# A change to a kernel

A Trainium2 kernel in raw Bass. Each change is traced through the code before it is run; then its result is given, and at the end why.

## The inputs

From the reference program:

~~~python
D_MODEL = 2048
BATCH = 1
SEQ = 256
DEPTH = 1
CHUNK = 64
N_META = 16
CONV_WIDTH = D_MODEL // 2
CONV_GROUPS = 8
CONV_KERNEL = 31
HEAD_DIM = 128
N_DELTA_HEADS = (D_MODEL // 2) // HEAD_DIM
DELTA_WIDTH = N_DELTA_HEADS * HEAD_DIM
SHORT_CONV = 4
MIX_WIDTH = CONV_WIDTH + DELTA_WIDTH
N_GROUPS = 4
EXPERTS_PER_GROUP = 8
N_EXPERTS = N_GROUPS * EXPERTS_PER_GROUP
TOP_K = 2
D_EXPERT = 512
EPS = 1e-6
IN_COLS = 2 * CONV_WIDTH + 4 * DELTA_WIDTH + 2 * N_DELTA_HEADS
kernel_name = 'hybrid_conformer_deltanet_hmoe'
_drawn_inputs = setup_inputs
def setup_inputs(seed: int = 0) -> dict:
    key = jax.random.key(seed)
    ks = jax.random.split(key, 24)
    f32 = jnp.float32
    def nrm(k, shape, scale):
        return jax.random.normal(k, shape, f32) * scale
    dt = jnp.exp(jax.random.uniform(ks[9], (DEPTH, N_DELTA_HEADS), f32, math.log(1e-3), math.log(1e-1)))
    return {
        'x': nrm(ks[0], (BATCH, SEQ, D_MODEL), 1.0),
        'meta': nrm(ks[1], (N_META, D_MODEL), 1.0),
        'attn_norm': 1.0 + nrm(ks[2], (DEPTH, D_MODEL), 0.02),
        'w_in': nrm(ks[3], (DEPTH, D_MODEL, IN_COLS), D_MODEL ** -0.5),
        'conv_dw_w': nrm(ks[4], (DEPTH, CONV_KERNEL, CONV_WIDTH), CONV_KERNEL ** -0.5),
        'conv_dw_b': nrm(ks[5], (DEPTH, CONV_WIDTH), 0.02),
        'conv_ln_g': 1.0 + nrm(ks[6], (DEPTH, CONV_WIDTH), 0.02),
        'conv_ln_b': nrm(ks[7], (DEPTH, CONV_WIDTH), 0.02),
        'short_conv_w': nrm(ks[8], (DEPTH, SHORT_CONV, 3 * DELTA_WIDTH), SHORT_CONV ** -0.5),
        'a_log': jnp.log(jax.random.uniform(ks[10], (DEPTH, N_DELTA_HEADS), f32, 1.0, 16.0)),
        'dt_bias': dt + jnp.log(-jnp.expm1(-dt)),
        'delta_norm_g': 1.0 + nrm(ks[11], (DEPTH, HEAD_DIM), 0.02),
        'w_out': nrm(ks[12], (DEPTH, MIX_WIDTH, D_MODEL), MIX_WIDTH ** -0.5),
        'ffn_norm': 1.0 + nrm(ks[13], (DEPTH, D_MODEL), 0.02),
        'w_group': nrm(ks[14], (DEPTH, D_MODEL, N_GROUPS), D_MODEL ** -0.5),
        'b_group': nrm(ks[15], (DEPTH, N_GROUPS), 0.01),
        'w_router': nrm(ks[16], (DEPTH, D_MODEL, N_EXPERTS), D_MODEL ** -0.5),
        'b_router': nrm(ks[17], (DEPTH, N_EXPERTS), 0.01),
        'w_gate': nrm(ks[18], (DEPTH, N_EXPERTS, D_MODEL, D_EXPERT), D_MODEL ** -0.5),
        'w_up': nrm(ks[19], (DEPTH, N_EXPERTS, D_MODEL, D_EXPERT), D_MODEL ** -0.5),
        'w_down': nrm(ks[20], (DEPTH, N_EXPERTS, D_EXPERT, D_MODEL), D_EXPERT ** -0.5),
        'final_norm': 1.0 + nrm(ks[21], (D_MODEL,), 0.02),
    }
def setup_inputs(seed=0):
    import zlib
    import numpy as np
    out = dict(_drawn_inputs(seed))
    spreads = {}
    factors = {'attn_norm': 3.403,
     'conv_ln_g': 12.531,
     'conv_ln_b': 24.536,
     'delta_norm_g': 3.714,
     'ffn_norm': 2.875,
     'b_group': 177.141,
     'b_router': 5.294,
     'final_norm': 21.144,
     'conv_dw_b': 3.368}
    for name, (base, spread) in spreads.items():
        noise = np.random.default_rng([zlib.crc32(name.encode()), seed]).standard_normal(out[name].shape)
        drawn = base * np.exp(spread * noise) if base else spread * noise
        out[name] = jnp.asarray(drawn.astype(out[name].dtype))
    for name, factor in factors.items():
        out[name] = (out[name] * factor).astype(out[name].dtype)
    return out
~~~

## The kernel

This version passes the check below. Parts that the changes do not touch are left out, as marked.

~~~python
from contextlib import ExitStack
import concourse.bass as bass
import numpy as np
from concourse import mybir
F32 = mybir.dt.float32
I32 = mybir.dt.int32
U32 = mybir.dt.uint32
ALU = mybir.AluOpType
ACT = mybir.ActivationFunctionType
AX = mybir.AxisListType.X
P = 128
D = 2048
KD = D // P
META = 16
SEQ = 256
TT = SEQ // P
T = META + SEQ
# ... lines 18 to 29 left out
EPS = 1e-6
# ... lines 31 to 43 left out
def shape_constants():
# ... lines 45 to 56 left out
    for n, b in enumerate(LEVELS):
# ... lines 58 to 61 left out
def delta_events(engine, c):
# ... lines 63 to 67 left out
    if engine == "dve":
        return ["turn", "decay"] + (["att"] if c else []) + ["lvl0", "rhs"] + [h[1] for h in halves] + ["apply"] + \
            (["scale", "back"] if c else [])
# ... lines 71 to 89 left out
def tile_order():
    tiles, b = [], 0
    while b < len(BLOCKS):
        kind, first = BLOCKS[b]
        if kind == "b":
            tiles += [(k, first + j, b + i, j) for two in ((0, 1), (2, 3)) for i, k in enumerate("ba") for j in two]
# ... lines 96 to 103 left out
TILES = tile_order()
LAST_C = [max(n for n, tl in enumerate(TILES) if tl[0] == "c" and tl[1] % 8 // 4 == hh) for hh in range(2)]
LAST_V = [max(n for n, tl in enumerate(TILES) if tl[0] == "c" and tl[1] // 4 == 4 + hh) for hh in range(2)]
C_ORDER = [tl[1] for tl in TILES if tl[0] == "c"]
TILES_THROUGH = [1 + max(n for n, tl in enumerate(TILES) if tl[2] == b) for b in range(len(BLOCKS))]
# ... lines 109 to 113 left out
N_FIRST, N_ROWS, N_LATER = 2, 8, 10
PAUSE_AFTER = [{"turn": 1}] + [{"turn": 1, "decay": 1, "a1": 1, "apply": 1}] * 2
def step_slots():
    slots = [False] * (4 * len(TILES))
# ... lines 118 to 122 left out
                slots[q] = True
            q += 1 + PAUSE_AFTER[c].get(event, 0)
    return [slots[i:i + 4] for i in range(0, len(slots), 4)]
STEP_SLOTS = step_slots()
FIRST_STEP = LAST_V[0] + 2
def unused(kind, channel):
# ... lines 129 to 135 stand in the diff
DOWN_BANKS, LAST_DOWN_BANKS = (3, 4), (5, 6)
TAPS_BEFORE = 11
TAPS_BETWEEN = 2
def hybrid_kernel(nc, x, meta, attn_norm, w_in, conv_dw_w, conv_dw_b, conv_ln_g, conv_ln_b, short_conv_w,
                  a_log, dt_bias, delta_norm_g, w_out, ffn_norm, w_group, b_group, w_router, b_router,
                  w_gate, w_up, w_down, final_norm, cst_in, masks_in, out):
    with ExitStack() as ctx:
        def sb(name, cols, dt=F32):
            return ctx.enter_context(nc.sbuf_tensor(name, [P, cols], dt))
        def sem(name):
            return ctx.enter_context(nc.semaphore(name))
        ring = sb("ring", SLOTS * SLOT)
        region_h = sb("region_h", 4096)
        region_u = sb("region_u", KD * T)
        region_qy = sb("region_qy", QKV * (T + 3) + 8 * (HISTORY + T))
        region_s = sb("region_s", 1536)
        region_m = sb("region_m", 4096 + 4 * T + BANK)
# ... lines 153 to 156 left out
        w_ba = sb("w_ba", KD * 16 + 16)
        w_rt = sb("w_rt", KD * 36 + CAP - 36)
        g_ffn_pm = sb("g_ffn_pm", KD)
# ... lines 160 to 162 left out
        small = sb("small", 416)
        rounds_i = sb("rounds_i", 2, I32)
        idx_u = sb("idx_u", 32, U32)
        banks = [ctx.enter_context(nc.psum_tensor(f"bank{i}", [P, BANK], F32))[:, :] for i in range(8)]
        slot = [ring[:, SLOT * s:SLOT * (s + 1)] for s in range(SLOTS)]
        region_q, region_y = region_qy[:, 0:QKV * (T + 3)], region_qy[:, QKV * (T + 3):]
        gate_e, conv_acc = region_m[:, 4096:4096 + 2 * T], region_m[:, 4096 + 2 * T:4096 + 4 * T]
        lmask1 = region_m[:, 4096 + 4 * T:]
        big = [ring[:, BIG * i:BIG * (i + 1)] for i in range(6)] + [region_qy[:, BIG * i:BIG * (i + 1)] for i in range(2)]
        half_a, half_b, down_w = [big[0:2], big[4:6]], big[2:4], big[6:8]
        ident, upper, lower = cst[:, C_ID:C_ID + P], cst[:, C_UP:C_UP + P], cst[:, C_LOW:C_LOW + P]
        supper, ones = cst[:, C_SUP:C_SUP + P], cst[:, C_ONE:C_ONE + P]
        mask3 = masks[:, :].rearrange("p (l n) -> p l n", n=P)
        g_attn, g_ffn, g_delta = cols[:, 0:16], cols[:, 16:32], cols[:, 32:33]
        short_w = cols[:, 57:153].rearrange("p (j c) -> p j c", c=QKV)
# ... lines 178 to 185 stand in the diff
        glu = region_y.rearrange("p (c t) -> p c t", t=HISTORY + T)
        mixT = region_m[:, 0:4096].rearrange("p (c t) -> p c t", t=SEQ)
        def temp(n, base=region_h):
            return base[:, BANK * n:BANK * (n + 1)].rearrange("p (h n) -> p h n", h=4)
        k_tok, r_tok, scratch, decay, att, ug, x_inv, y_inv = (temp(n) for n in range(8))
# ... lines 191 to 194 left out
        h_res = region_h[:, :].rearrange("p (t n) -> p t n", t=TT)
        un = region_u[:, 0:4096].rearrange("p (t n) -> p t n", t=TT)
# ... lines 197 to 199 left out
        baT = region_s[:, 0:T]
# ... lines 201 to 203 left out
        logits_tok = [banks[2][:, SEQ + 36 * t:SEQ + 36 * (t + 1)] for t in range(TT)]
# ... lines 205 to 211 left out
        sel_g = region_m[:, 0:256].rearrange("p (t n) -> p t n", t=TT)
        sel_w = region_m[:, 256:512].rearrange("p (t n) -> p t n", t=TT)
        sel_wT = region_m[:, 512:768]
        fin_b = half_a[1][0][:, 0:D]
        junk2 = region_m[:, 768:2816]
        ssq = small[:, 0:3]
        rstd = small[:, 3:6]
        ba_tok = small[:, 8:56].rearrange("p (c n) -> p c n", c=3)
        beta = small[:, 56:80].rearrange("p (c n) -> p c n", c=3)
        gdec = small[:, 80:104].rearrange("p (c n) -> p c n", c=3)
        ta = small[:, 104:128].rearrange("p (c n) -> p c n", c=3)
        tb = small[:, 128:152].rearrange("p (c n) -> p c n", c=3)
        ea = small[:, 152:160]
        egs = small[:, 160:232].rearrange("p (c n) -> p c n", c=3)
        kk, rk, qq, rq = (small[:, 232 + 4 * i:236 + 4 * i] for i in range(4))
# ... lines 227 to 232 stand in the diff
        gi = small[:, 104:120].rearrange("p (t n) -> p t n", t=TT)
        gneg = small[:, 128:136].rearrange("p (t n) -> p t n", t=TT)
        gex = small[:, 136:144].rearrange("p (t n) -> p t n", t=TT)
        pg = small[:, 144:146]
        ngm = small[:, 146:148]
        es = small[:, 148:212].rearrange("p (t n) -> p t n", t=TT)
        ev = small[:, 212:228].rearrange("p (t n) -> p t n", t=TT)
        ei = small[:, 228:244].rearrange("p (t n) -> p t n", t=TT)
        dv = small[:, 244:246]
        ex = small[:, 246:248]
        w1 = small[:, 248:250]
        w2 = small[:, 250:252]
        oh1 = small[:, 252:316].rearrange("p (t n) -> p t n", t=TT)
        oh2 = small[:, 316:380].rearrange("p (t n) -> p t n", t=TT)
        cmx = small[:, 380:381]
        rnd = small[:, 381:384]
        ssh = small[:, 384:386]
        rsh = small[:, 386:388]
        idx3 = idx_u[:, :].rearrange("p (a t n) -> p a t n", a=2, t=TT)
        rank3 = masks[:, 0:TT * NE].rearrange("p (t n) -> p t n", t=TT)
        comb3 = masks[:, TT * NE:2 * TT * NE].rearrange("p (t n) -> p t n", t=TT)
        slot_full = [sem(f"slot_full{s}") for s in range(SLOTS)]
        slot_free = [sem(f"slot_free{s}") for s in range(SLOTS)]
        x_loaded0 = sem("x_loaded0")
        x_loaded1 = sem("x_loaded1")
        meta_loaded = sem("meta_loaded")
        first_loaded = sem("first_loaded")
# ... lines 260 to 265 left out
        rstd_ready = sem("rstd_ready")
# ... lines 267 to 269 left out
        b_full = sem("b_full")
        d_full = [[sem(f"d_full{x_}{i}") for i in range(2)] for x_ in range(2)]
        first_quarter = sem("first_quarter")
        b_half_free = sem("b_half_free")
        b_half_full = sem("b_half_full")
        a2_full = sem("a2_full")
# ... lines 276 to 283 stand in the diff
        ut_act = sem("ut_act")
        cols_turned = sem("cols_turned")
        cols_ready = sem("cols_ready")
        ba_done = sem("ba_done")
        ba_copied = sem("ba_copied")
        ba_turned = sem("ba_turned")
# ... lines 290 to 347 left out
        class Order:
            def __init__(self, eng, s):
                self.eng, self.s, self.n, self.base = eng, s, 0, 0
            def then(self, ins):
                ins.then_inc(self.s, 1)
                self.n += 1
                return ins
            def settle(self):
                self.eng.wait_ge(self.s, self.base + self.n)
        def b4(ap, n=P):
            return ap.unsqueeze(2).to_broadcast([ap.shape[0], 4, n])
        def m4(ap):
            return ap.unsqueeze(1).to_broadcast([ap.shape[0], 4, ap.shape[1]])
        bk = [b_[:, :].rearrange("p (h n) -> p h n", h=4) for b_ in banks]
        lnh = small[:, 388:389]
# ... lines 363 to 379 left out
        def _(sp):
            sp.dma_start(x_in[:, 0, :], x_v[:, 0, :]).then_inc(x_loaded0, 16)
            sp.dma_start(x_in[:, 1, :], x_v[:, 1, :]).then_inc(x_loaded1, 16)
# ... lines 383 to 452 left out
            def load_b_in_halves(u):
                for h in range(2):
# ... lines 455 to 458 left out
                    for v, view in enumerate((gate_v, up_v)):
                        sp.dma_start(half_b[v][:, 2048 * h:2048 * (h + 1)], view[u, 1][:, 2048 * h:2048 * (h + 1)]
                                     ).then_inc((b_half_full, b_full)[h], 16)
            def load_d(e, ahead, u):
                if isinstance(u, int) and u + ahead == 0:
                    sp.wait_ge(out_done, 4 * TT)
# ... lines 465 to 468 left out
            def load_last_d(u):
                sp.wait_ge(a_free, u + 1)
                sp.dma_start(half_a[0][1], down_v[NE - 1, 1]).then_inc(d_full[1][1], 16)
                for f, full in enumerate((d_full[1][0], last_quarter_full)):
# ... lines 473 to 489 left out
            for h in range(2):
                sp.wait_ge(first_quarter, h + 1)
                for v, view in enumerate((gate_v, up_v)):
# ... lines 493 to 495 left out
            for v, view in enumerate((gate_v, up_v)):
# ... lines 497 to 521 left out
            for n, i in enumerate(STORE_ORDER):
                if i in SCALED_BY_ACT:
                    sp.wait_ge(fin_scaled, SCALED_BY_ACT.index(i) + 1)
                else:
                    sp.wait_ge(fin_dve, [j for j in STORE_ORDER if j not in SCALED_BY_ACT].index(i) + 1)
                sp.dma_start(out_v[:, i // 4, column(i)], un[:, i // 4, column(i)]).then_inc(out_stored, 16)
            sp.wait_ge(out_stored, 16 * 4 * TT)
        @block.tensor
        def _(pe):
            mm, tr = nc.tensor.matmul, nc.tensor.transpose
            pe.wait_ge(warm_zeroed, 1)
            for _ in range(WARM):
# ... lines 534 to 552 stand in the diff
                tr(banks[7][:, 0:57], rows[0:57, 0:P], ident[0:57, 0:57])
                for i, (n, at) in enumerate(((96, 57), (124, 153), (124, 277))):
                    last = tr(banks[7][:, at:at + n], rows[0:n, P * (i + 1):P * (i + 2)], ident[0:n, 0:n])
                last.then_inc(cols_turned, 1)
            def gate_products():
                pe.wait_ge(later_loaded, 16 * N_LATER)
                pe.wait_ge(zeroed, 4)
                for k in range(KD):
                    side = 32 * (k % 4)
                    last = mm(banks[4][side:side + 32, 0:T], w_ba[:, 16 * k:16 * k + 32], uT[:, k, :],
                              start=k < 4, stop=k >= KD - 4)
                last.then_inc(ba_done, 1)
            def gate_turns():
                pe.wait_ge(ba_copied, 1)
                for c, (t0, m) in enumerate(CHUNKS):
                    last = mm(banks[5][0:m, 16 * c:16 * (c + 1)], baT[:, t0:t0 + m], fold4, start=True, stop=True)
                last.then_inc(ba_turned, 1)
            def decay_sums():
                pe.wait_ge(gate_dve, 6)
                for c, (t0, m) in enumerate(CHUNKS):
# ... lines 573 to 576 left out
                last.then_inc(gsum_done, 1)
            def project(n, b, j, width):
                if n >= 2:
                    pe.wait_ge((tile_read0, tile_read1)[n % 2], n // 2)
                for g in range(4):
                    s = 4 * (b % 3) + g
# ... lines 583 to 589 stand in the diff
                    for k in range(4):
                        last = mm(banks[n % 2][:, 0:width], slot[s][:, 512 * k + P * j:512 * k + P * (j + 1)],
                                  uT[:, 4 * g + k, T - width:T], start=g == k == 0, stop=g == k == 3)
                    if g == 3:
                        last.then_inc(tile_done, 1)
                    elif j == 3:
                        last.then_inc(slot_free[s], 1)
                    yield
            def delta():
                pe.wait_ge(gexp_ready, 9)
                prev = None
                for g in GROUPS:
# ... lines 602 to 609 left out
                    for j, h in heads:
                        tr(bk[2][0:m, j, :], k_(h), ident)
                        tr(bk[3][0:m, j, :], v_(h), ident)
                        if c:
                            tr(bk[4][0:m, j, :], q_(h), ident)
# ... lines 615 to 628 left out
                    for j, h in heads:
                        last = tr(bk[3][0:m, j, 0:m], lmask[0][0:m, j, 0:m], ident[0:m, 0:m])
# ... lines 631 to 637 left out
                    for v in range(1, n_levels(c)):
                        pe.wait_ge(delta_pool, POOL_AT[(g, f"mask{v}")])
                        pe.wait_ge(delta_dve, DVE_AT[(g, "lvl0" if v == 1 else f"b{v - 1}")])
                        for j, h in heads:
# ... lines 642 to 647 left out
                            else:
                                for b_, lo in zip(A_BANKS, HALVES):
# ... lines 650 to 654 left out
                        for j, h in heads:
# ... lines 656 to 663 left out
                            else:
                                for b_, lo in zip(Y_BANKS, HALVES):
                                    last = mm(bk[b_][lo, j, lo], x_inv[lo, j, lo], scratch[lo, j, lo], start=True, stop=True)
                                for b_, lo in zip(X_BANKS, HALVES[:1 if v == JOIN - 1 else 2]):
# ... lines 668 to 684 left out
                    if c:
                        pe.wait_ge(delta_dve, DVE_AT[(g, "scale")])
                        for j, h in heads:
                            last = tr(bk[3][:, j, :], o_tok[:, j, :], ident)
                        last.then_inc(delta_pe, 1)
# ... lines 690 to 700 stand in the diff
                if n == 2:
                    turn_rows()
                if n == 10:
                    gate_products()
                if n == 11:
# ... lines 706 to 708 left out
            for _ in steps:
                pass
            def project_out(t, chunks, quarters=range(4)):
                for n_k in chunks:
# ... lines 713 to 719 left out
                    for q in quarters:
                        last = mm(banks[4 * t + q], mixT[:, k, P * t:P * (t + 1)], w_slots[n_k][:, BANK * q:BANK * (q + 1)],
                                  start=n_k == 0, stop=n_k == KD - 1)
                        if n_k == KD - 1:
# ... lines 724 to 727 left out
            def router_turn(t, g):
# ... lines 729 to 732 left out
                for k in range(4):
                    last = tr(banks[g % 2][:, P * k:P * (k + 1)], h_res[:, t, P * (4 * g + k):P * (4 * g + k + 1)], ident)
                last.then_inc(un_turned, 1)
            def router_product(t, g):
# ... lines 737 to 742 left out
                for k in range(4):
                    n, side = 4 * g + k, CAP * (k % 2)
                    last = mm(banks[2][side:side + CAP, P * t:P * (t + 1)], w_rt[:, 36 * n:36 * n + CAP], uTf[g % 2][:, k, :],
                              start=n < 2, stop=n >= KD - 2)
# ... lines 747 to 758 left out
            for q, tile_read in enumerate((tile_read0, tile_read1)):
                pe.wait_ge(tile_read, len(TILES) // 2)
                for _ in project_out(0, range(4), (q,)):
                    pass
            pe.wait_ge(delta_dve, DVE_AT[(GROUPS[-1], "back")])
            for _ in project_out(0, range(4), (2, 3)):
                pass
# ... lines 766 to 768 left out
            for _ in project_out(0, range(4, SQUARES_AFTER)):
                pass
# ... lines 771 to 773 left out
            for _ in project_out(0, range(SQUARES_AFTER, KD)):
                pass
            pe.wait_ge(ln_act, 8)
            first_router = router_steps(0)
            for n_k, _ in enumerate(project_out(1, range(SLOTS))):
# ... lines 779 to 808 left out
            pe.wait_ge(h_ready, 4 * TT)
# ... lines 810 to 814 left out
            pe.wait_ge(route_dve, TT)
# ... lines 816 to 969 left out
        def _(act):
# ... lines 971 to 981 left out
            def rstd_of(i, m):
                own.then(act_fn(lnt[0:m, i:i + 1], ssq[0:m, i:i + 1], ACT.Ln, bias=EPS, scale=1.0 / D))
                own.settle()
                act_fn(rstd[0:m, i:i + 1], lnt[0:m, i:i + 1], ACT.Exp, scale=-0.5).then_inc(rstd_ready, 1)
            rows_of = ((ffn_norm, 16), (delta_norm_g, 32), (conv_dw_b, 33), (conv_ln_g, 41), (conv_ln_b, 49))
            act.dma_start(m_in, meta).then_inc(meta_loaded, 16)
            act.dma_start(ident, cst_in[:, 0:P]).then_inc(first_loaded, 16)
            act.dma_start(rows[0:16, 0:P], attn_norm[0].rearrange("(r n) -> r n", n=P)).then_inc(first_loaded, 16)
            for a, r in rows_of:
                act.dma_start(rows[r:r + a.shape[1] // P, 0:P], a[0].rearrange("(r n) -> r n", n=P)).then_inc(rows_loaded, 16)
            act.wait_ge(meta_loaded, 16)
# ... lines 993 to 1008 stand in the diff
                last.then_inc(ut_act, 1)
            def take_raw(n, i):
                act.wait_ge(tile_done, n + 1)
                if i == 0:
                    act.wait_ge(zeroed, 5)
                skip = unused("c", C_ORDER[i])
                act_fn(raw[:, C_ORDER[i], SHORT - 1 + skip:], banks[n % 2][:, 0:T - skip], ACT.Copy).then_inc(
                    (tile_read0, tile_read1)[n % 2], 1)
            def silu_raw(i):
                act.wait_ge(short_done, i + 1)
                t0 = META if C_ORDER[i] < NH else 0
                act_fn(raw[:, C_ORDER[i], SHORT - 1 + t0:], conv_acc[:, T * (i % 2) + t0:T * (i % 2 + 1)], ACT.Silu
                       ).then_inc(silu_done, 1)
            def gate_logits():
                ln_exp_table()
                act.wait_ge(gate_dve, 2)
                act_fn(tb[:, :, :], ta[:, :, :], ACT.Exp, scale=-1.0).then_inc(gate_act, 1)
                act_fn(beta[:, :, :], ba_tok[:, :, 0:NH], ACT.Exp, scale=-1.0).then_inc(gate_act, 1)
                act.wait_ge(later_loaded, 16 * N_LATER)
                act_fn(ea, alog_b[:, :], ACT.Exp).then_inc(gate_act, 1)
                act.wait_ge(gate_act, 1)
                act_fn(ta[:, :, :], tb[:, :, :], ACT.Ln, bias=1.0).then_inc(gate_act, 1)
            def decays():
                ln_exp_table()
                act.wait_ge(gsum_done, 1)
                for c, (_, m) in enumerate(CHUNKS):
                    for at, n_ in ((0, m), (8, m), (16, P)):
                        act_fn(egs[0:n_, c, at:at + 8], banks[6][0:n_, 24 * c + at:24 * c + at + 8], ACT.Exp
                               ).then_inc(gexp_ready, 1)
            def delta():
                for g in GROUPS:
# ... lines 1040 to 1042 left out
                    act_fn(k_tok[0:m], bk[2][0:m], ACT.Copy)
                    act_fn(r_tok[0:m], bk[3][0:m], ACT.Copy)
                    last = act_fn(scratch[0:m], bk[2][0:m], ACT.Square)
                    if c:
                        last = act_fn(x_inv[0:m], bk[4][0:m], ACT.Square)
# ... lines 1048 to 1051 left out
                    own.then(act_fn(lnt[0:m], kk[0:m], ACT.Ln, bias=EPS))
                    if c:
                        own.then(act_fn(lnq[0:m], qq[0:m], ACT.Ln, bias=EPS))
                    own.settle()
                    own.then(act_fn(rk[0:m], lnt[0:m], ACT.Exp, scale=-0.5))
                    if c:
                        own.then(act_fn(rq[0:m], lnq[0:m], ACT.Exp, scale=-0.5))
                        own.then(act_fn(rq2[0:m], lnq[0:m], ACT.Exp, scale=-1.0))
                    act.wait_ge(delta_pe, PE_AT[(g, "decay")])
                    act_fn(decay[0:m, :, 0:m], bk[6][0:m, :, 0:m], ACT.Exp).then_inc(delta_act, 1)
                    if c:
                        act_fn(att[0:m, :, 0:m], bk[7][0:m, :, 0:m], ACT.Exp).then_inc(delta_act, 1)
                    yield
                    yield
                    for v in range(1, n_levels(c)):
# ... lines 1067 to 1069 left out
                        if c == 0:
                            last = act_fn(scratch[0:m, :, 0:m], bk[3][0:m, :, 0:m], ACT.Copy)
                        elif v == JOIN:
                            last = act_fn(scratch[0:CAP, :, CAP:P], bk[3][0:CAP, :, CAP:P], ACT.Copy)
                        else:
                            for b_, lo in zip(A_BANKS, HALVES):
                                last = act_fn(scratch[lo, :, lo], bk[b_][lo, :, lo], ACT.Copy)
# ... lines 1077 to 1080 left out
                    act_fn(w_tok[0:m], bk[7][0:m], ACT.Copy).then_inc(delta_act, 1)
                    yield
                    if c:
                        ln_exp_table()
                        act.wait_ge(delta_dve, DVE_AT[(g, "apply")])
                        own.then(act_fn(lnt[0:m], oo[0:m], ACT.Ln, bias=EPS))
                        own.settle()
                        act_fn(ro[0:m], lnt[0:m], ACT.Exp, scale=-0.5).then_inc(delta_act, 1)
# ... lines 1089 to 1122 left out
            for i in range(4):
                act.wait_ge(ln_dve, i + 1)
                act_fn(ln_sq[i], mixT[:, 2 * i:2 * i + 2, :], ACT.Square).then_inc(ln_act, 1)
            for i in range(4):
                act.wait_ge(ln_pe, 5 + i)
                own.then(act_fn(ln_sq[i], banks[4 + i][:, :].rearrange("p (c n) -> p c n", c=2), ACT.Ln, bias=EPS,
                                scale=1.0 / P))
                own.settle()
                act_fn(ln_sq[i], ln_sq[i], ACT.Exp, scale=-0.5).then_inc(ln_act, 1)
# ... lines 1132 to 1136 left out
            for t in range(TT):
# ... lines 1138 to 1146 left out
                act_fn(rsh[:, t:t + 1], lnh, ACT.Exp, scale=-0.5).then_inc(h_rstd, 1)
                def normalise(g):
                    act_fn(un[:, t, BANK * g:BANK * (g + 1)].rearrange("p (k q) -> p k q", k=4),
                           h_res[:, t, :].rearrange("p (q k) -> p k q", k=KD)[:, 4 * g:4 * g + 4, :], ACT.Copy,
                           scale=rsh[:, t:t + 1]).then_inc(un_ready, 1)
                act.wait_ge(h_rstd, t + 1)
                act.wait_ge(logit_part, 4 * (t + 1))
                act_fn(lgT[:, P * t:P * (t + 1)], banks[2][:, P * t:P * (t + 1)], ACT.Copy).then_inc(logits_copied, 1)
# ... lines 1155 to 1157 left out
                act_fn(gex[:, t, :], g8[:, t, 0:NG], ACT.Exp, bias=ngm[:, t:t + 1], accum_out=pg[:, t:t + 1]
                       ).then_inc(route_act, 1)
                act.wait_ge(route_second, t + 1)
                act_fn(ex[:, t:t + 1], dv[:, t:t + 1], ACT.Exp).then_inc(route_act, 1)
# ... lines 1162 to 1166 left out
            def take_hidden(u, x_):
                act.wait_ge(hid_turned, u + 1)
                act_fn(hidT[:, x_], banks[2][:, 0:KF * CAP].rearrange("p (k n) -> p k n", k=KF), ACT.Copy
                       ).then_inc(hidt_ready, 1)
            def take_weights(p):
                act.wait_ge(selw_turned, p + 1)
                act_fn(sel_wT, banks[7][:, 0:SEQ], ACT.Copy).then_inc(selw_ready, 1)
            def take_y(u, x_, bank=DOWN_BANKS[1]):
                act.wait_ge(down_done, u + 1)
                for v in range(2):
                    c0 = 1024 * v + BANK
                    last = act_fn(ypair[CAP * x_:CAP * (x_ + 1), c0:c0 + BANK], banks[bank][CAP * v:CAP * (v + 1), :], ACT.Copy)
# ... lines 1179 to 1210 left out
            for t in range(TT):
                for q in range(4):
                    act.wait_ge(scatter_read, first_added + 4 * t + q)
                    v = column(q)
                    own.then(act_fn(junk2[:, v], h_res[:, t, v], ACT.Square, accum_out=ssp[:, q:q + 1]))
                own.settle()
                own.then(act_fn(ssq4, ssp, ACT.Copy, accum_out=ssh[:, t:t + 1]))
                own.settle()
                own.then(act_fn(lnh, ssh[:, t:t + 1], ACT.Ln, bias=EPS, scale=1.0 / D))
                own.settle()
                act_fn(rsh[:, t:t + 1], lnh, ACT.Exp, scale=-0.5).then_inc(fin_act, 1)
            act.wait_ge(fin_act, 2)
            for n, i in enumerate(SCALED_BY_ACT):
                act.wait_ge(fin_multiplied, n + 1)
                v = column(i)
                act_fn(un[:, 1, v], un[:, 1, v], ACT.Copy, scale=rsh[:, 1:2]).then_inc(fin_scaled, 1)
        @block.vector
        def _(dve):
            tt, ts, stt = dve.tensor_tensor, dve.tensor_scalar, dve.scalar_tensor_tensor
            own = Order(dve, order_dve)
# ... lines 1231 to 1262 stand in the diff
                dve.tensor_copy(cols[:, 57:153], banks[7][:, 57:153])
                dve.tensor_copy(cols[:, 153:401], banks[7][:, 153:401]).then_inc(cols_ready, 1)
                dve.wait_ge(cols_ready, 2)
            def gates():
                dve.wait_ge(ba_turned, 1)
                dve.wait_ge(zeroed, 5)
                dve.wait_ge(later_loaded, 16 * N_LATER)
                dve.tensor_copy(ba_tok[0:META, 0, :], banks[5][0:META, 0:16])
                step(dve.tensor_copy(ba_tok[:, 1:3, :], banks[5][:, 16:48].rearrange("p (c n) -> p c n", c=2)))
                dtb3 = dt_b[:, :].unsqueeze(1).to_broadcast([P, 3, NH])
                tt(tb[:, :, :], ba_tok[:, :, NH:], dtb3, ALU.add).then_inc(gate_dve, 1)
                dve.wait_ge(gate_dve, 1)
                stt(out=ta[:, :, :], in0=tb[:, :, :], scalar=-1.0, in1=tb[:, :, :], op0=ALU.mult, op1=ALU.max)
                ts(gdec[:, :, :], tb[:, :, :], 0.0, None, ALU.max).then_inc(gate_dve, 1)
                dve.wait_ge(gate_act, 4)
                tt(gdec[:, :, :], gdec[:, :, :], ta[:, :, :], ALU.add).then_inc(gate_dve, 1)
                dve.wait_ge(gate_dve, 3)
                stt(out=gdec[:, :, :], in0=gdec[:, :, :], scalar=-1.0, in1=ea.unsqueeze(1).to_broadcast([P, 3, NH]),
                    op0=ALU.mult, op1=ALU.mult).then_inc(gate_dve, 1)
                ts(beta[:, :, :], beta[:, :, :], 1.0, None, ALU.add).then_inc(gate_dve, 1)
                dve.wait_ge(gate_dve, 5)
                dve.reciprocal(beta[:, :, :], beta[:, :, :]).then_inc(gate_dve, 1)
            def short_conv(n, i):
                ch = C_ORDER[i]
                t0 = META if ch < NH else 0
                acc = conv_acc[:, T * (i % 2) + t0:T * (i % 2 + 1)]
# ... lines 1289 to 1291 left out
                step(ts(acc, raw[:, ch, t0:T], short_w[:, 0, ch:ch + 1], None, ALU.mult))
                for j in range(1, SHORT):
                    ins = stt(out=acc, in0=raw[:, ch, j + t0:j + T], scalar=short_w[:, j, ch:ch + 1], in1=acc,
                              op0=ALU.mult, op1=ALU.add)
                    if j < SHORT - 1:
                        step(ins)
                    else:
                        ins.then_inc(short_done, 1)
            def delta():
                dve.wait_ge(gexp_ready, 9)
                for g in GROUPS:
# ... lines 1303 to 1307 left out
                    tt(ug[0:m, :, 0:m], m4(upper[0:m, 0:m]), b4(gdec[0:m, c, hs4], m), ALU.mult)
                    dve.wait_ge(delta_act, ACT_AT[(g, "turn")])
                    last = dve.tensor_reduce(kk[0:m], scratch[0:m], AX, ALU.add)
                    if c:
                        last = dve.tensor_reduce(qq[0:m], x_inv[0:m], AX, ALU.add)
# ... lines 1313 to 1315 left out
                    own.then(tt(decay[0:m, :, 0:m], decay[0:m, :, 0:m], bk[5][0:m, :, 0:m], ALU.mult))
                    own.then(tt(coef_b[0:m], beta[0:m, c, hs4], rk[0:m], ALU.mult))
                    if c:
                        tt(coef_a[0:m], e_up, rk[0:m], ALU.mult)
                    own.settle()
                    step(tt(coef_s[0:m], coef_b[0:m], rk[0:m], ALU.mult))
                    tt(decay[0:m, :, 0:m], decay[0:m, :, 0:m], b4(coef_s[0:m], m), ALU.mult).then_inc(delta_dve, 1)
                    if c:
                        dve.wait_ge(delta_act, ACT_AT[(g, "att")])
                        tt(att[0:m, :, 0:m], att[0:m, :, 0:m], bk[2][0:m, :, 0:m], ALU.mult).then_inc(delta_dve, 1)
                    yield
                    dve.wait_ge(delta_pe, PE_AT[(g, "lvl0")])
                    tt(y_inv[0:m, :, 0:m], m4(ident[0:m, 0:m]), bk[3][0:m, :, 0:m], ALU.subtract)
                    tt(x_inv[0:m, :, 0:m], m4(ident[0:m, 0:m]), lmask[0][0:m, :, 0:m], ALU.subtract).then_inc(delta_dve, 1)
                    yield
                    if c:
                        step(tt(scratch[0:m], bk[5][0:m], b4(coef_a[0:m]), ALU.mult))
                        own.then(tt(r_tok[0:m], r_tok[0:m], scratch[0:m], ALU.subtract))
                        tt(o_tok[0:m], bk[2][0:m], b4(e_up), ALU.mult)
                        own.settle()
                    tt(r_tok[0:m], r_tok[0:m], b4(coef_b[0:m]), ALU.mult).then_inc(delta_dve, 1)
# ... lines 1337 to 1354 left out
                    if c:
# ... lines 1356 to 1361 left out
                        else:
                            dve.wait_ge(delta_pool, POOL_AT[(g, "fade")])
                            tt(state[:, hs4], state[:, hs4], bk[6], ALU.add).then_inc(delta_dve, 1)
                        dve.wait_ge(delta_act, ACT_AT[(g, "norm")])
                        step(stt(out=coef_o, in0=ro, scalar=HD ** -0.5, in1=rq, op0=ALU.mult, op1=ALU.mult))
                        tt(o_tok, o_tok, b4(coef_o), ALU.mult).then_inc(delta_dve, 1)
# ... lines 1368 to 1382 left out
            def conv():
                for j0 in range(0, 8, 2):
                    for tap in range(TAPS):
                        for j in (j0, j0 + 1):
# ... lines 1387 to 1390 left out
                            stt(out=acc, in0=glu[:, j, tap:tap + SEQ], scalar=dw_w[:, tap, j:j + 1],
                                in1=acc if tap else cols[:, 33 + j:34 + j].to_broadcast([P, SEQ]),
                                op0=ALU.mult, op1=ALU.add).then_inc(conv_tap, 1)
# ... lines 1394 to 1429 left out
            for n, (kind, j, _, _) in enumerate(TILES):
# ... lines 1431 to 1445 left out
                if n == 10:
                    dve.wait_ge(ba_done, 1)
                    dve.tensor_copy(baT, banks[4][:, 0:T]).then_inc(ba_copied, 1)
# ... lines 1449 to 1453 left out
            for i in range(4):
                pr = mixT[:, 2 * i:2 * i + 2, :]
                dve.wait_ge(ln_pe, i + 1)
                stt(out=pr, in0=banks[4 + i][:, :].rearrange("p (c n) -> p c n", c=2), scalar=-1.0 / P, in1=pr,
                    op0=ALU.mult, op1=ALU.add).then_inc(ln_dve, 1)
# ... lines 1459 to 1490 left out
            def exponents(t):
                ts(ngm[:, t:t + 1], gm8[:, t, 0:1], -1.0, None, ALU.mult).then_inc(route_first, 1)
                tt(dv[:, t:t + 1], ev[:, t, 1:2], ev[:, t, 0:1], ALU.subtract).then_inc(route_second, 1)
# ... lines 1494 to 1519 left out
            def add_out(t, q):
                dve.wait_ge(out_done, 4 * t + q + 1)
                v = h_res[:, t, BANK * q:BANK * (q + 1)]
                tt(v, v, banks[4 * t + q][:, :], ALU.add).then_inc(h_ready, 1)
            def take_turned(t, g):
# ... lines 1525 to 1528 left out
                tt(uTf[g % 2], bk[g % 2], b4(g_ffn[:, 4 * g:4 * g + 4]), ALU.mult).then_inc(utf_ready, 1)
# ... lines 1530 to 1575 left out
            def gated_hidden(u, x_):
# ... lines 1577 to 1579 left out
                tt(hid[CAP:P, :], hs[CAP:P, :], banks[x_][CAP:P, :], ALU.mult).then_inc(hid_ready, 1)
# ... lines 1581 to 1586 left out
            def add_block(i, sb):
                v = h_res[:, i // 4, column(i)]
                tt(v, v, banks[sb[i % len(sb)]][:, :], ALU.add).then_inc(scatter_read, 1)
# ... lines 1590 to 1645 left out
        def _(pool):
            pool.memset(region_h[:, 0:P + BANK], 0.0).then_inc(warm_zeroed, 1)
            pool.memset(glu[:, :, 0:HISTORY], 0.0).then_inc(zeroed, 1)
            pool.memset(ba_tok[:, :, :], 0.0).then_inc(zeroed, 1)
            pool.memset(w_rt[:, KD * 36:], 0.0).then_inc(zeroed, 1)
            pool.memset(w_ba[:, KD * 16:], 0.0).then_inc(zeroed, 1)
            pool.wait_ge(x_turned, 2 * 4 + 1)
# ... lines 1653 to 1712 left out
~~~

## The check

Each version is built for the chip and then run in the instruction-level simulator with its race detector on. The run must end, and the outputs must be finite and agree with the reference within bounds. A version can fail by a data race, a semaphore race, a deadlock, NaN or inf, wrong values, a read of memory that it has not written, or a refusal by the build. The simulator fills memory that was never written with NaN and refuses most reads of bytes that still belong to an earlier tile.

## Change 1, to the kernel above

~~~diff
--- before.py
+++ after.py
@@ -129,7 +129,11 @@
     return META - SHORT + 1 if kind == "c" and channel < NH else 0
 SQUARES_AFTER = 7
 WARM = 6
-UT_BY_DVE, UT_BY_ACT = (0, 1, 2, 4, 6), (3, 5, 7)
+UT_BY_DVE, UT_BY_ACT = (0, 1, 2, "meta", 4, 6), (3, 5, 7)
+def at_dve(i):
+    return UT_BY_DVE.index(i)
+def turned_at(i):
+    return 1 + i + (i >= 4)
 GATHER_FIRST = (5, 6, 4, 7)
 SCALED_BY_ACT, STORE_ORDER = (4, 5), (0, 1, 2, 3, 4, 6, 5, 7)
 SCATTER_BANKS, LAST_SCATTER_BANKS = (2, 7, 5, 6), (2, 7, 0, 1)
@@ -178,8 +182,6 @@
         dw_w = cols[:, 153:401].rearrange("p (j c) -> p j c", c=8)
         x_in = region_q[:, 0:4096].rearrange("p (t n) -> p t n", t=TT)
         m_in = region_m[0:META, 0:D]
-        diag_x = [region_h[:, 1024 + P * t:1024 + P * (t + 1)] for t in range(TT)]
-        diag_m = region_h[0:META, 1024 + P * TT:1024 + P * TT + META]
         junk = region_u[:, 0:D]
         uT = region_u[:, 0:KD * T].rearrange("p (k t) -> p k t", t=T)
         raw = region_q.rearrange("p (c t) -> p c t", t=T + 3)
@@ -227,6 +229,8 @@
         coef_s, coef_a, coef_b, coef_o = (small[:, 248 + 4 * i:252 + 4 * i] for i in range(4))
         oo, ro, rq2, lnt = (small[:, 264 + 4 * i:268 + 4 * i] for i in range(4))
         lnq = small[:, 280:284]
+        half_ssq = small[:, 280:282]
+        half_bias = small[:, 282:284]
         logit = small[:, 0:72].rearrange("p (t n) -> p t n", t=TT)
         g8 = small[:, 72:88].rearrange("p (t n) -> p t n", t=TT)
         gm8 = small[:, 88:104].rearrange("p (t n) -> p t n", t=TT)
@@ -276,8 +280,10 @@
         fin_scaled = sem("fin_scaled")
         fin_multiplied = sem("fin_multiplied")
         logit_part = sem("logit_part")
-        diag_ready = sem("diag_ready")
+        x_normed = sem("x_normed")
         x_squared = sem("x_squared")
+        m_normed = sem("m_normed")
+        x_half_normed = sem("x_half_normed")
         warm_zeroed = sem("warm_zeroed")
         x_turned = sem("x_turned")
         ut_dve = sem("ut_dve")
@@ -534,19 +540,25 @@
                 mm(banks[7], region_h[:, 0:P], region_h[:, P:P + BANK], start=True, stop=True)
             pe.wait_ge(first_loaded, 16 * N_FIRST)
             tr(banks[7][:, 0:16], rows[0:16, 0:P], ident[0:16, 0:16]).then_inc(cols_turned, 1)
-            pe.wait_ge(diag_ready, 1)
-            for k in range(KD):
-                last = mm(banks[1][:, META * k:META * (k + 1)], m_in[:, P * k:P * (k + 1)], diag_m, start=True, stop=True)
-            last.then_inc(x_turned, 1)
+            def warm(n):
+                for _ in range(n):
+                    mm(banks[7][:, 256:], region_h[:, 0:P], region_h[:, P:P + 256], start=True, stop=True)
             for i in range(2 * 4):
                 t, g = i // 4, i % 4
-                if g == 0:
-                    pe.wait_ge(diag_ready, 2 + t)
+                if i == 4:
+                    pe.wait_ge(m_normed, 1)
+                    for k in range(KD):
+                        last = tr(banks[1][:, META * k:META * (k + 1)], m_in[:, P * k:P * (k + 1)], ident[0:META, 0:META])
+                    last.then_inc(x_turned, 1)
+                    warm(2)
+                if g < 2:
+                    pe.wait_ge(x_normed, 1 + t)
+                else:
+                    pe.wait_ge(x_half_normed, 1 + t)
                 if i >= 5:
-                    pe.wait_ge(ut_dve, 2 + UT_BY_DVE.index(i - 5))
+                    pe.wait_ge(ut_dve, 1 + at_dve(i - 5))
                 for k in range(4):
-                    last = mm(bk[2 + i % 5][:, k, :], x_in[:, t, P * (4 * g + k):P * (4 * g + k + 1)], diag_x[t],
-                              start=True, stop=True)
+                    last = tr(bk[2 + i % 5][:, k, :], x_in[:, t, P * (4 * g + k):P * (4 * g + k + 1)], ident)
                 last.then_inc(x_turned, 1)
             def turn_rows():
                 pe.wait_ge(rows_loaded, 16 * N_ROWS)
@@ -583,7 +595,7 @@
                     if n == 0:
                         for i in (g, 4 + g):
                             if i in UT_BY_DVE:
-                                pe.wait_ge(ut_dve, 2 + UT_BY_DVE.index(i))
+                                pe.wait_ge(ut_dve, max(1 + at_dve(i), 1 + at_dve("meta")))
                             else:
                                 pe.wait_ge(ut_act, 1 + UT_BY_ACT.index(i))
                     pe.wait_ge(slot_full[s], 16 * loads_through(b))
@@ -690,11 +702,7 @@
                         yield
                     prev = g
             steps = delta()
-            for _ in zip(*(project(n, TILES[n][2], TILES[n][3], T) for n in range(2))):
-                pass
             for n, (kind, ch, b, j) in enumerate(TILES):
-                if n < 2:
-                    continue
                 for quarter, _ in enumerate(project(n, b, j, SEQ if kind == "z" else T - unused(kind, ch))):
                     if STEP_SLOTS[n][quarter]:
                         next(steps, None)
@@ -993,16 +1001,22 @@
             own.then(act_fn(region_h[0:META, D:], m_in, ACT.Square, accum_out=ssq[0:META, 0:1]))
             own.settle()
             rstd_of(0, META)
-            act.wait_ge(x_squared, 1)
-            rstd_of(1, P)
-            act.wait_ge(x_loaded1, 16)
-            own.then(act_fn(region_h[:, D:], x_in[:, 1, :], ACT.Square, accum_out=ssq[:, 2:3]))
-            own.settle()
-            rstd_of(2, P)
+            act.wait_ge(rstd_ready, 1)
+            act_fn(m_in, m_in, ACT.Copy, scale=rstd[0:META, 0:1]).then_inc(m_normed, 1)
+            for t, loaded in enumerate((x_loaded0, x_loaded1)):
+                act.wait_ge(loaded, 16)
+                own.then(act_fn(region_h[:, D:D + D // 2], x_in[:, t, 0:D // 2], ACT.Square, accum_out=ssq[:, t + 1:t + 2]))
+                own.settle()
+                act.wait_ge(x_squared, t + 1)
+                own.then(act_fn(lnt[:, t + 1:t + 2], ssq[:, t + 1:t + 2], ACT.Ln, bias=half_bias[:, t:t + 1], scale=1.0 / D))
+                own.settle()
+                act_fn(rstd[:, t + 1:t + 2], lnt[:, t + 1:t + 2], ACT.Exp, scale=-0.5).then_inc(rstd_ready, 1)
+                act.wait_ge(rstd_ready, 2 + t)
+                act_fn(x_in[:, t, D // 2:], x_in[:, t, D // 2:], ACT.Copy, scale=rstd[:, t + 1:t + 2]).then_inc(x_half_normed, 1)
             act.wait_ge(cols_ready, 1)
             for i in UT_BY_ACT:
                 t, g = i // 4, i % 4
-                act.wait_ge(x_turned, 2 + i)
+                act.wait_ge(x_turned, turned_at(i))
                 for k in range(4):
                     last = act_fn(uT[:, 4 * g + k, META + P * t:META + P * (t + 1)], bk[2 + i % 5][:, k, :], ACT.Copy,
                                   scale=g_attn[:, 4 * g + k:4 * g + k + 1])
@@ -1231,32 +1245,36 @@
             def step(ins):
                 own.then(ins)
                 own.settle()
-            dve.wait_ge(x_loaded0, 16)
-            stt(out=junk, in0=x_in[:, 0, :], scalar=1.0, in1=x_in[:, 0, :], op0=ALU.mult, op1=ALU.mult,
-                accum_out=ssq[:, 1:2]).then_inc(x_squared, 1)
-            def take_rstd(n, diag, m):
-                dve.wait_ge(rstd_ready, n + 1)
-                ts(diag, ident[0:m, 0:m], rstd[0:m, n:n + 1], None, ALU.mult).then_inc(diag_ready, 1)
-            dve.wait_ge(first_loaded, 16 * N_FIRST)
-            dve.wait_ge(warm_zeroed, 1)
-            take_rstd(0, diag_m, META)
-            take_rstd(1, diag_x[0], P)
+            def square_half(t):
+                dve.wait_ge((x_loaded0, x_loaded1)[t], 16)
+                v = x_in[:, t, D // 2:]
+                step(stt(out=region_h[:, D // 2:D], in0=v, scalar=1.0, in1=v, op0=ALU.mult, op1=ALU.mult,
+                         accum_out=half_ssq[:, t:t + 1]))
+                ts(half_bias[:, t:t + 1], half_ssq[:, t:t + 1], 1.0 / D, EPS, ALU.mult, ALU.add).then_inc(x_squared, 1)
+            def normalise_half(t):
+                dve.wait_ge(rstd_ready, 2 + t)
+                v = x_in[:, t, 0:D // 2]
+                ts(v, v, rstd[:, t + 1:t + 2], None, ALU.mult).then_inc(x_normed, 1)
+            def take_x(i):
+                t, g = i // 4, i % 4
+                dve.wait_ge(x_turned, turned_at(i))
+                tt(uT[:, 4 * g:4 * g + 4, META + P * t:META + P * (t + 1)], bk[2 + i % 5], b4(g_attn[:, 4 * g:4 * g + 4]), ALU.mult
+                   ).then_inc(ut_dve, 1)
+            square_half(0)
+            normalise_half(0)
             dve.wait_ge(cols_turned, 1)
             dve.tensor_copy(cols[:, 0:16], banks[7][:, 0:16]).then_inc(cols_ready, 1)
-            def take_x(i):
-                t, g = i // 4, i % 4
-                dve.wait_ge(x_turned, 2 + i)
-                tt(uT[:, 4 * g:4 * g + 4, META + P * t:META + P * (t + 1)], bk[2 + i % 5], b4(g_attn[:, 4 * g:4 * g + 4]), ALU.mult
-                   ).then_inc(ut_dve, 1)
             dve.wait_ge(cols_ready, 1)
-            dve.wait_ge(x_turned, 1)
+            square_half(1)
+            take_x(0)
+            take_x(1)
+            normalise_half(1)
+            take_x(2)
+            dve.wait_ge(x_turned, 5)
             tt(uT[:, :, 0:META], banks[1][:, 0:KD * META].rearrange("p (k n) -> p k n", n=META),
                g_attn.unsqueeze(2).to_broadcast([P, KD, META]), ALU.mult).then_inc(ut_dve, 1)
-            take_x(0)
-            take_x(1)
-            take_rstd(2, diag_x[1], P)
-            for i in UT_BY_DVE[2:]:
-                take_x(i)
+            take_x(4)
+            take_x(6)
             def take_rows():
                 dve.wait_ge(cols_turned, 2)
                 dve.tensor_copy(cols[:, 16:57], banks[7][:, 16:57])
~~~

### Trace

1. The hunks, in order.
- Constants: `UT_BY_DVE` gains "meta" at place 3; new `at_dve`, `turned_at`.
- `diag_x` and `diag_m` (in region_h) are dropped.
- `half_ssq` = small 280:282 and `half_bias` = small 282:284.
- Semaphores: `diag_ready` goes; `x_normed`, `m_normed`, `x_half_normed` come.
- PE prologue: transposes against `ident` replace the diagonal products; meta moves to between i=3 and i=4 on bank 1; `warm(2)` writes bank 7, columns 256:512.
- `project` waits on `ut_dve` with a max; tiles 0 and 1 are no longer zipped.
- ACT: squares half of each x tile, forms rstd, scales m_in and the upper half of x_in in place.
- DVE: squares the upper half, scales the lower half, takes tiles in a new order.

2. `x_turned` counts. PE increments once for each of i=0..3 (1 to 4), meta gives 5, then i=4..7 give 6 to 9. `turned_at(0)`=1, `turned_at(3)`=4, `turned_at(4)`=6, `turned_at(7)`=9. DVE waits for 5 before meta. Pool's `2 * 4 + 1` is 9. All agree.

3. `ut_dve` counts. DVE order is 0, 1, 2, meta, 4, 6, giving 1 to 6. PE at i=5, 6, 7 reuses banks 2, 3, 4 and waits for 1, 2, 3, the reads of i=0, 1, 2. i=3 and i=4 use banks 5 and 6, with no reuse. In `project(0)`, g=0 waits max(1,4)=4 and then 5; g=1 waits 4 and `ut_act` 2; g=2 waits 4 and 6; g=3 waits `ut_act` 1 and 3. Meta columns are complete before the first product, and bank 1 is read before tile 1 writes it.

4. Is there a cycle? PE i=0 needs `x_normed` 1, so DVE `normalise_half(0)`, so `rstd_ready` 2, so ACT t=0, so `x_squared` 1, which DVE gives first. i=2 needs `x_half_normed` 1, also from ACT t=0. DVE then waits for `cols_turned` 1, issued by PE before i=0. `square_half(1)` precedes `take_x(0)`, so ACT t=1 is fed. PE i=4 needs `x_normed` 2, which follows `take_x(1)` and needs `x_turned` 2, and `rstd_ready` 3 from ACT t=1. No cycle appears.

5. Arithmetic of rstd. `half_bias` = half_ssq/D + EPS, and ACT takes Ln(ssq/D + half_bias), then Exp at -0.5: the full mean square plus EPS. The bias is a [P,1] operand, which the Trainium skill's ScalarE page allows. Transposing a scaled x equals multiplying by the scaled diagonal.

6. In-place hazards. ACT overwrites x_in columns 1024:2048 only after `x_squared` t+1, whose increment sits behind `step` on DVE's square. DVE overwrites columns 0:1024 after `rstd_ready` 2+t, behind ACT's `own.settle()`. PE reads g<2 (columns 0:1024) after `x_normed` and g>=2 after `x_half_normed`. m_in is scaled after its settled square and waits for `rstd_ready` 1. These orders hold.

7. Scratch. DVE writes region_h 1024:2048, ACT 2048:3072 (meta's square 2048:4096 on 16 partitions, settled). Pool zeroes 0:640, and warm reads 0:384. They are disjoint. DVE's second square follows the settled first one. The dropped DVE wait on `first_loaded` guarded the diagonals' read of `ident`, now gone, and the one on `warm_zeroed` concerned columns that the diagonals did not share. small 280:284 aliases `lnq`, used only in delta.

8. Unzipped tiles: does the width change? Both previously used T; now it is `T - unused(...)`, or SEQ for z. Consumers read with skip 0:T-skip for c tiles, so a first tile with a skip would have misaligned tokens in the passing version; the width stays T. `FIRST_STEP` = LAST_V[0] + 2 suggests no delta step in tiles 0 and 1, though the lines filling the slots are left out. All `uT` waits finish in tile 0, and slot release at j==3 is unchanged.

9. Bank 7. PE writes `banks[7][:, 0:16]` and increments `cols_turned`. DVE reads it with `dve.tensor_copy(cols[:, 0:16], banks[7][:, 0:16]).then_inc(cols_ready, 1)`, now placed after `square_half(0)` and `normalise_half(0)`. PE later runs `mm(banks[7][:, 256:], ...)` twice. Which wait puts the copy before these? After it increments `cols_turned`, PE's waits up to warm are `x_normed` 1, `x_half_normed` 1 and `m_normed` 1. `x_normed` 1 is incremented by the scaling before the copy. The other two come from ACT, which in that stretch waits on loads, `rstd_ready` and `x_squared` 1, all earlier than the copy. The first PE wait that implies the copy is `x_normed` 2 (or `ut_dve` 1), and both come after warm.

10. So the DVE read of bank 7 and the PE writes to bank 7 are unordered on all 128 partitions. The columns are disjoint (0:16 against 256:512), so no bytes are shared. The Trainium skill's PSUM page, however, says a TensorE write and a VectorE read in one bank and quadrant collide even at disjoint columns, and asks for a guard by bank. Is the distance in time enough? Thirty-two transposes separate `x_normed` 1 from warm and usually cover the short copy, but that is timing, not a semaphore.

11. Does the old code have this pattern here? Its initial warm precedes the transpose on the same engine, and `turn_rows` follows tile waits on `ut_dve`, after the copy. The unordered pair is new. The later `turn_rows` write stays ordered.

12. Weighing: counts, values, liveness and waits close elsewhere. The remaining fault is the unguarded bank 7 pair, which exists in the ordering graph on every schedule but overlaps in time only if DVE is late. A detector that works by bank and by ordering is expected to report it; one that compares bytes or actual times would let the version through. The forecast is a PSUM bank race between warm and the DVE copy, with real doubt.

Verdict before the run: it fails with a data race (chance of passing: 42 in 100).

### Result

The version failed with a data race.

~~~text
PsumBankConflict: PSUM bank conflict (core 0): PE WRITE(bank7) and the earlier DVE READ(bank7) both use PSUM bank 7, partitions 0-31, and nothing orders them: the earlier instruction is DVE instruction #4 and engine PE is only synchronized with DVE instructions through #3.
Prior Instruction I-5136 : DVE TensorCopy wait:S[cols_turned]>=1 out=[dt.float32@cols_set:[[401, 128], [1, 16]]] in=[dt.float32@bank7_set:[[512, 128], [1, 16]]]  update:S[cols_ready]++1
Current Instruction I-506 :  PE Matmult out=[dt.float32@bank7_set+256:[[512, 128], [1, 256]]] in=[dt.float32@region_h_set+128:[[4096, 128], [1, 256]], dt.float32@region_h_set:[[4096, 128], [1, 128]]] start_tensor_calc=True stop_tensor_calc=True tile_size=(128, 128) tile_position=(0, 0) 
~~~

## Trying a fix

Steps 9 to 11 found this. The PE `Matmult` at `bank7_set+256` is `warm(2)`. DVE instruction #4 is the `cols[:, 0:16]` copy; PE is ordered only through #3, the scaling that gives `x_normed` 1. PE must wait for the copy's own `cols_ready` increment.

~~~diff
--- before.py
+++ after.py
@@ -551,4 +551,5 @@
                         last = tr(banks[1][:, META * k:META * (k + 1)], m_in[:, P * k:P * (k + 1)], ident[0:META, 0:META])
                     last.then_inc(x_turned, 1)
+                    pe.wait_ge(cols_ready, 1)
                     warm(2)
                 if g < 2:
~~~

The copy itself increments `cols_ready`, so both warm products now follow its read of bank 7. The copy needs `rstd_ready` 2 and `cols_turned` 1, neither of which needs i=4, so no cycle arises. The second `cols_ready` increment stays behind DVE's wait for the first and PE's `turn_rows`. Other bank reuses are covered by `ut_dve` and `ut_act`. A fault hidden behind this one, perhaps in left-out lines, is the remaining risk. Chance of passing: 88 in 100.

The patched version passed the check.

The pass confirms that the `cols_ready` wait orders both warm products behind the DVE read of bank 7. It cures the fault. It gives up PE's freedom to start `warm(2)` while DVE has yet to finish that copy; the i=4 transposes already waited for `x_normed` 2, which follows the copy. Moving the copy ahead of `normalise_half(0)`, so that `x_normed` 1 implies it, is another place to mend, not run. The patched version was not run on a chip.

## Why change 1 failed

The rule that decides the case comes from the Trainium skill's PSUM page: two engines in one bank and 32-partition quadrant collide even at disjoint columns if they access it at once, so such a pair needs a semaphore guard by bank and quadrant. Before the change, PE wrote nothing to bank 7 between the `cols_turned` 1 transpose and `turn_rows`, which followed the `ut_dve` waits and so the copy.

On a chip, an overlap in time would raise `PSUM_COLLISION` and could corrupt the copied `g_attn` columns. The 32 transposes between make overlap unlikely but order nothing; not run.

The trace in hindsight. Steps 9 and 10 decided the case, and both hold. The 32 transposes of step 10 recount as 16 for i=0..3 and 16 for meta.

Step 8 rested partly on left-out lines, through "suggests no delta step in tiles 0 and 1" and the skipped consumers; the pass of the patched version shows no failure there. Step 12's doubt about a detector that compares bytes or actual times is settled: the message reports by bank, partitions and ordering. The pass also supports the trace's account of counts, waits and liveness in the simulator.

To carry over. When filler matmuls are added or a PSUM copy is moved later on its queue, list the other engines' accesses to the filler's whole bank, in the quadrants that the filler writes, and find the semaphore wait that orders each one. Disjoint columns and intervening work do not supply it.
